# A change to a kernel

A Trainium2 kernel in Tile. Each change is traced through the code before it is run; then its result is given, and at the end why.

## The inputs

From the reference program:

~~~python
D_MODEL = 1024
BATCH = 1
SEQ = 256
DEPTH = 2
HEAD_DIM = 64
GRID_W = 64
Q_BLOCK = 128
EPS = 1e-6
NEG_BIG = -1e30
F_MIN = 1e-6
A_HEADS = 6
A_KV_HEADS = 2
ROPE_THETA = 10000.0
B_HEADS = 4
B_KEY_DIM = 64
B_CHUNK = 64
C_HEADS = 6
C_KV_HEADS = 2
C_BRANCHES = ((128, 1), (512, 4), (2048, 16))
D_FF = 2816
CONV_W = 3
A_W = A_HEADS * HEAD_DIM
B_W = B_HEADS * HEAD_DIM
B_K = B_HEADS * B_KEY_DIM
C_W = C_HEADS * HEAD_DIM
MIX_W = A_W + B_W + C_W
SPLITS = (A_W, A_KV_HEADS * HEAD_DIM, A_KV_HEADS * HEAD_DIM,
          B_K, B_K, B_K, B_W, B_W,
          C_W, C_KV_HEADS * HEAD_DIM, C_KV_HEADS * HEAD_DIM)
IN_W = sum(SPLITS)
CONV_CH = 512
CONV_K = 3
FOX_HEADS = 8
FOX_WIDTH = FOX_HEADS * HEAD_DIM
EVEN_IN = 3 * CONV_CH + 3 * FOX_WIDTH + FOX_HEADS
NSA_GROUPS = 4
NSA_HPG = 4
NSA_HEADS = NSA_GROUPS * NSA_HPG
NSA_WIDTH = NSA_HEADS * HEAD_DIM
NSA_KV = NSA_GROUPS * HEAD_DIM
CMP_LEN = 32
CMP_STRIDE = 16
SLC_LEN = 64
SLC_TOPN = 16
WINDOW = 512
SLC_QCHUNK = 16
def setup_inputs(seed=0):
    out = dict(first_inputs(seed))
    for name, value in second_inputs(seed + 1).items():
        if name != "x":
            out[name + "_2"] = value
    return out
def setup_inputs(seed=0):
    import zlib
    import numpy as np
    out = dict(_drawn_inputs(seed))
    spreads = {}
    factors = {'norm_g': 4.089,
     'a_q_norm': 8.0,
     'a_k_norm': 8.0,
     'b_out_norm': 8.0,
     'c_q_norm': 8.0,
     'c_k_norm': 8.0,
     'conv_b': 5.767,
     'ada_b_2': 5.015,
     'norm_g_2': 2.739,
     'even_q_g_2': 56.248,
     'even_k_g_2': 56.525,
     'odd_b_gate_2': 64.0,
     'odd_q_g_2': 47.817,
     'odd_k_g_2': 43.206,
     'odd_cmp_pos_2': 50.295,
     'rel_table_2': 26.28,
     'even_b_f_2': 30.912,
     'odd_cmp_w1_2': 3.312,
     'odd_cmp_w2_2': 2.738,
     'peer_w_q_2': 3.102,
     'peer_keys_2': 3.149,
     'peer_u_2': 3.807,
     'peer_v_2': 3.122}
    for name, (base, spread) in spreads.items():
        noise = np.random.default_rng([zlib.crc32(name.encode()), seed]).standard_normal(out[name].shape)
        drawn = base * np.exp(spread * noise) if base else spread * noise
        out[name] = jnp.asarray(drawn.astype(out[name].dtype))
    for name, factor in factors.items():
        out[name] = (out[name] * factor).astype(out[name].dtype)
    return out
~~~

## The kernel

This version passes the check below. Parts that the changes do not touch are left out, as marked.

~~~python
from contextlib import ExitStack
import math
import numpy as np
import concourse.bass as bass
import concourse.tile as tile
from concourse import mybir
from concourse.masks import make_identity
F32 = mybir.dt.float32
F32R = mybir.dt.float32r
BF16 = mybir.dt.bfloat16
I32 = mybir.dt.int32
U32 = mybir.dt.uint32
U8 = mybir.dt.uint8
AF = mybir.ActivationFunctionType
OP = mybir.AluOpType
AX = mybir.AxisListType
PSUM = bass.MemoryType.PSUM
S = 256
D = 1024
NCH = 8
EPS = 1e-6
NEG = -1e30
NFF = 22
NE = 128
NH = 112
J_TOP = 72
J_W0 = 38
# ... lines 28 to 33 stand in the diff
    return np.ascontiguousarray(
        w.reshape(K // 128, 128, N // 128, 128).transpose(2, 1, 0, 3)
    ).reshape(N // 128, 128, (K // 128) * 128)
def _rows(w, per):
    K, N = w.shape
    return np.ascontiguousarray(
        w.reshape(K // 128 // per, per, 128, N).transpose(0, 2, 1, 3)
    ).reshape(K // 128 // per, 128, per * N)
def _cols(v):
    return v.reshape(-1, 128).T
def _hd(w, o, h):
    return w[:, o + 64 * h : o + 64 * h + 64]
def _dup(g):
    return np.concatenate([g, g])[:, None]
def _pad(v):
    out = np.zeros((128, 1), np.float32)
    out[: v.shape[0], 0] = v
    return out
def _first_w_in(w):
    parts = []
    for h in range(4):
        parts += [_hd(w, 896, h), _hd(w, 1152, h)]
    parts += [w[:, 640:896], w[:, 1664:1920]]
    for c in range(3):
        parts += [_hd(w, 0, c), _hd(w, 0, 3 + c)]
    parts += [w[:, 384:512]]
    for c in range(3):
        parts += [_hd(w, 1920, c), _hd(w, 1920, 3 + c)]
    parts += [w[:, 2304:2432]]
    v = np.concatenate([w[:, 512:640], w[:, 1408:1664], w[:, 2432:2560]], axis=1)
    return _blocks(np.concatenate(parts, axis=1)), _rows(v, 2)
def _first_w_out(w):
    parts = []
    for o in (0, 640):
        for c in range(3):
            parts += [w[o + 64 * c : o + 64 * c + 64], w[o + 64 * (3 + c) : o + 64 * (3 + c) + 64]]
    parts.append(w[384:640])
# ... lines 71 to 76 left out
def _even_w_in(w):
    parts = [w[:, 1536:2048], w[:, 2048:2560]]
    for j in range(4):
        for o in (512, 1024, 0):
            parts.append(w[:, o + j * 128 : o + j * 128 + 128])
# ... lines 82 to 87 left out
def _odd_w_in(w):
    parts = [w[:, 1024:1280], w[:, 1280:1536], w[:, 1536:1792], w[:, 2048:2304]]
    for h in _NSA_HEADS:
        parts.append(_hd(w, 0, h))
# ... lines 92 to 99 left out
def _vectors(i):
    cols = []
    at = [0]
    def put(name, a):
        a = np.ascontiguousarray(a, dtype=np.float32)
        assert a.shape[0] == 128
        VEC[name] = (at[0], a.shape[1])
        at[0] += a.shape[1]
        cols.append(a)
# ... lines 109 to 121 left out
    VEC["split"] = (at[0], 0)
    for l in range(2):
# ... lines 124 to 126 left out
        if l == 0:
            VEC["split"] = (VEC["split"][0], at[0])
# ... lines 129 to 140 left out
def _constants():
    c = {}
    sel = np.zeros((128, 12, 32), np.float32)
    for ch in range(12):
        sel[:64, ch, 2 * ch] = 1
        sel[64:, ch, 2 * ch + 1] = 1
    c["c_sel"] = sel.reshape(128, 384)
    c["c_selT"] = np.ascontiguousarray(sel.transpose(2, 1, 0)).reshape(32, 1536)
# ... lines 149 to 172 left out
    for lv in range(7):
        m = 1 << lv
        same = (a[:, None] // (2 * m)) == (a[None, :] // (2 * m))
        masks.append(same & ((a[:, None] // m) != (a[None, :] // m)))
# ... lines 177 to 185 left out
    oh = np.zeros((33, 384), np.float32)
    for k in range(384):
        if dist[k] >= 0:
            oh[bucket[k], k] = 1
        else:
            oh[32, k] = NEG
    c["c_rel"] = oh
# ... lines 193 to 199 left out
def _arrays(i):
    a = {}
    a["xT"] = np.ascontiguousarray(i["x"][0].T.reshape(8, 128, S).transpose(1, 0, 2)).reshape(128, 8 * S)
    a["c1"] = i["c"]
    a["c2"] = i["c_2"]
    for l in range(2):
        a[f"ada{l}"] = _ada(i["w_ada"][l])
        a[f"win{l}"], a[f"wv{l}"] = _first_w_in(i["w_in"][l])
        a[f"wout{l}"] = _first_w_out(i["w_out"][l])
        a[f"wup{l}"] = _ffn_up(i["w_up"][l])
        a[f"wdn{l}"] = _blocks(i["w_down"][l])
        a[f"ada{2 + l}"] = _ada(i["ada_w_2"][l])
        a[f"pwq{l}"] = _blocks(i["peer_w_q_2"][l])
        keys = i["peer_keys_2"][l]
        kt = np.zeros((128, 256), np.float32)
        kt[:64, :128] = keys[0].T
        kt[64:, 128:] = keys[1].T
        a[f"pk{l}"] = kt
        u = i["peer_u_2"][l].reshape(128, 128, 8, 128)
        a[f"pu{l}"] = np.ascontiguousarray(u.transpose(1, 3, 2, 0)).reshape(128, 128, 1024)
        a[f"pv{l}"] = np.ascontiguousarray(i["peer_v_2"][l].reshape(128, 128, 1024).transpose(1, 0, 2))
    a["ewin"], a["ewv"], a["ewf"] = _even_w_in(i["even_w_in_2"][0])
    a["ewout"] = _blocks(i["even_w_out_2"][0])
    a["owin"], a["owv"], a["owg"] = _odd_w_in(i["odd_w_in_2"][0])
    a["owout"] = _odd_w_out(i["odd_w_out_2"][0])
    w1 = i["odd_cmp_w1_2"][0].reshape(2, 16, 128, 64)
    a["ocw1"] = np.ascontiguousarray(w1.transpose(2, 0, 1, 3)).reshape(128, 2048)
    a["ocw2"] = np.ascontiguousarray(i["odd_cmp_w2_2"][0].transpose(1, 0, 2)).reshape(64, 128)
    a["rel"] = i["rel_table_2"]
    a["vecs"] = _vectors(i)
    a.update(_constants())
    return {k: np.ascontiguousarray(v) for k, v in a.items()}
class Prog:
    def __init__(self, tc, A, out, first=0, last=8):
        self.tc, self.nc, self.A, self.out = tc, tc.nc, A, out
        self.first, self.last = first, last
# ... lines 236 to 241 stand in the diff
        kw = {}
        if space is not None:
            kw["space"] = space
        if side is not None:
            kw["side"] = side
        return self.tc.tile_pool(name=name, bufs=bufs, reuse_waits="tile", **kw)
    def vec(self, name, k=None):
# ... lines 249 to 259 stand in the diff
        if (l // 2, self.wn) not in self.csil:
            t = self.csp.tile([128, 1024], F32, name="csil", tag="csil", bufs=1)
            nc.sync.dma_start(t, self.A[f"c{l // 2 + 1}"].to_broadcast([128, 1024]))
            nc.scalar.activation(t, t, AF.Silu)
            self.csil[l // 2, self.wn] = t
        if o == 0:
            self.mods[l] = self.cp.tile([128, 48], F32, name=f"mod{l}")
        raw = self.load(self.A[f"ada{l}"][o], [128, 1024])
        nc.vector.tensor_tensor_reduce(
            out=raw, in0=raw, in1=self.csil[l // 2, self.wn], scale=1.0, scalar=0.0,
            op0=OP.mult, op1=OP.add, accum_out=self.mods[l][:, o : o + 1])
    def need(self, l, k):
        while self.ada and self.ada[0] < (l, 8 * k + 8):
            self.ada_step()
    def split(self, raw, shape, tag="w"):
        nc = self.nc
        hi = self.wp.tile(shape, F32R, name="whi", tag="whi", bufs=self.wbufs[1])
        lo = self.wp.tile(shape, F32R, name="wlo", tag="wlo", bufs=self.wbufs[1])
        nc.scalar.copy(hi, raw)
        nc.vector.tensor_sub(lo, raw, hi)
        return hi, lo
    def weights(self, es, raw, parts):
        self.wn += 1
        self.wbufs = (raw, parts)
        self.wp = self.csp = es.enter_context(self.pool(name=f"wts{self.wn}", bufs=2))
    def load(self, src, shape):
        raw = self.wp.tile(shape, F32, name="raw", tag="raw", bufs=self.wbufs[0])
        self.nc.sync.dma_start(raw, src)
        return raw
    def psum(self, es, mm, att=0):
        self.pn = getattr(self, "pn", 0) + 1
        self.mm = es.enter_context(self.pool(name=f"mm{self.pn}", bufs=mm, space=PSUM))
        if att:
            self.at = es.enter_context(self.pool(name=f"at{self.pn}", bufs=att, space=PSUM))
    def bank(self):
        return self.mm.tile([128, 512], F32, name="mm", tag="mm")
    def bank2(self):
        return self.bank().rearrange("p (a b)->p a b", a=2)
    def behind(self, ins, prev):
        if prev is not None:
            self.tc.add_manual_dep(ins.ins, prev.ins.name,
                                   mybir.DependencyInfo(mybir.DependencyClass.NoSync, mybir.DependencyReason.DATA),
                                   reason="groups of one bank")
    def mm3(self, ps, w, x, start, stop):
        nc = self.nc
        (wh, wl), (xh, xl) = w, x
        a = nc.tensor.matmul(ps, wh, xh, start=start, stop=False)
        nc.tensor.matmul(ps, wh, xl, start=False, stop=False)
        return a, nc.tensor.matmul(ps, wl, xh, start=False, stop=stop)
    def gemm(self, w, blocks, x, consume, kc=8, early=False):
        blocks = list(blocks)
        if early and self.pre is not None:
            n = min(EARLY, len(blocks))
            self.gemm_early(w, blocks[:n], consume)
            blocks = blocks[n:]
        for b in blocks:
            p = self.bank()[:, 0:S]
            self.gemm_block(p, w, b, x, kc)
            consume(b, p)
    def gemm_block(self, p, w, b, x, kc):
        k = 0
        while k < kc:
            kn = min(8, kc - k)
            raw = self.load(w[b][:, k * 128 : (k + kn) * 128].rearrange("p (k n)->p k n", n=128), [128, kn, 128])
            wh, wl = self.split(raw, [128, kn, 128])
            for q in range(kn):
# ... lines 326 to 332 stand in the diff
        for b in blocks:
            p = self.bank()
            self.gemm_block(p[:, 0 : S + 2], w, b, xa, 8)
            t = self.sq.tile([128, S + 2], F32, name="ev", tag="ev", bufs=2)
            nc.vector.tensor_mul(t[:, 0:S], p[:, 0:S], y)
            nc.scalar.copy(t[:, S : S + 2], p[:, S : S + 2])
            nc.scalar.activation(t[:, 0:S], t[:, 0:S], AF.Identity, bias=t[:, S : S + 1])
            consume(b, t[:, 0:S])
    def gemm_v(self, w, hi, lo, V):
        nc = self.nc
        ps = [self.bank() for _ in range(2)]
        for i in range(4):
            raw = self.load(w[i].rearrange("p (k n)->p k n", n=512), [128, 2, 512])
            wh, wl = self.split(raw, [128, 2, 512])
            for q in range(2):
                k = 2 * i + q
# ... lines 349 to 355 stand in the diff
        self.mm3(ps, w, x, start, stop)
    def rsqrt(self, pool, src, P, N, inv_n, tag):
        nc = self.nc
        t = pool.tile([128, 3, N], F32, name=tag, tag=tag)
        v, y, u = (t[:P, k, :] for k in range(3))
        nc.scalar.activation(y, src, AF.Abs_reciprocal_sqrt, bias=self.eps[:P, 0:1], scale=inv_n)
        nc.vector.tensor_scalar(out=v, in0=src, scalar1=inv_n, scalar2=EPS, op0=OP.mult, op1=OP.add)
        nc.vector.scalar_tensor_tensor(out=u, in0=y, scalar=-0.5, in1=y, op0=OP.mult, op1=OP.mult)
        nc.vector.tensor_mul(u, u, v)
        nc.vector.scalar_tensor_tensor(out=y, in0=u, scalar=1.5, in1=y, op0=OP.add, op1=OP.mult)
        return y
    def open_scratch(self):
        self.ns = ExitStack()
        self.nn = getattr(self, "nn", 0) + 1
        self.sq = self.ns.enter_context(self.pool(name=f"np{self.nn}", bufs=1, side="right"))
        self.pairs[1] = tuple(self.sq.tile([128, NCH, S + 2], F32R, name=f"pair1{c}") for c in "hl")
    def close_scratch(self):
        self.ns.close()
    def open_x(self, es, src):
        self.xn = getattr(self, "xn", 0) + 1
        xp = es.enter_context(self.pool(name=f"x{self.xn}", bufs=1, side="right"))
        self.X = xp.tile([128, NCH, S], F32, name="X")
        self.nc.scalar.dma_start(self.X, src.rearrange("p (c t)->p c t", c=NCH))
    def mod_part(self, l, k):
        nc = self.nc
        self.need(l, k)
        t = self.cp.tile([128, 8], F32, name=f"mp{l}{k}")
        nc.vector.tensor_add(t, self.mods[l][:, 8 * k : 8 * k + 8], self.vec(f"ada_b{l}")[:, 8 * k : 8 * k + 8])
        if k in (1, 4):
            nc.vector.scalar_tensor_tensor(out=t, in0=t, scalar=1.0, in1=self.vec(f"ng{l}{k // 4}"),
                                           op0=OP.add, op1=OP.mult)
        return t
    def pair(self, n):
        hi, lo = self.pairs[n]
        return hi[:, :, 0:S], lo[:, :, 0:S]
    def prepare(self, l, which):
        nc = self.nc
# ... lines 393 to 398 left out
        ps = self.ssp.tile([128, 512], F32, name="ss", tag="ss")
        self.ahead = (a, b, ps[:, 0:S], (hi, lo))
    def square(self, c):
        nc = self.nc
        sq = self.sq.tile([128, S], F32, name="sq", tag="sq", bufs=2)
        nc.scalar.activation(sq, self.X[:, c, :], AF.Square)
        nc.tensor.matmul(self.ahead[2], self.ones, sq, start=(c == 0), stop=(c == NCH - 1))
    def norm(self, l, which):
        nc = self.nc
        first = self.ahead is None
        if first:
            a = self.mod_part(l, 1 + 3 * which)
            b = self.mod_part(l, 0 + 3 * which)
            ps = self.ssp.tile([128, 512], F32, name="ss", tag="ss")
# ... lines 413 to 415 left out
        a, b, ss, xa = self.ahead
        self.ahead = None
        y = self.rsqrt(self.sq, ss, 128, S, 1.0 / D, "rs")
        hi, lo = self.h = self.pair(1 - which)
        for c in range(NCH):
            t = self.sq.tile([128, S], F32, name="sq", tag="sq", bufs=2)
# ... lines 422 to 427 left out
    def residual(self, gate, nxt=None):
        nc = self.nc
        if nxt is not None:
            self.prepare(*nxt)
        def consume(b, p):
            x = self.X[:, b, :]
            nc.vector.scalar_tensor_tensor(out=x, in0=p, scalar=gate[:, b : b + 1], in1=x, op0=OP.mult, op1=OP.add)
            if nxt is not None:
# ... lines 436 to 439 left out
                self.square(b)
        return consume
    def selectors(self, pool, n, nh):
        self.sel = pool.tile([128, n, nh], F32, name="sel")
        self.selT = pool.tile([nh, n, 128], F32, name="selT")
        self.nc.scalar.dma_start(self.sel, self.A["c_sel"].rearrange("p (a b)->p a b", b=32)[:, 0:n, 0:nh])
        self.nc.scalar.dma_start(self.selT, self.A["c_selT"].rearrange("p (a b)->p a b", b=128)[0:nh, 0:n, :])
    def head_ss(self, nh):
        ps = self.ssp.tile([128, 512], F32, name="ss", tag="ss")
        return ps[:nh, 0:S]
    def head_bc(self, rstd, nh, c):
        ps = self.mi.tile([128, 512], F32, name="mi", tag="mi")
        self.nc.tensor.matmul(ps[:, 0:S], self.selT[:nh, c, :], rstd, start=True, stop=True)
        return ps[:, 0:S]
    def probs_T(self, pool, P0, P1, causal):
        nc = self.nc
        pt = self.mi.tile([128, 2, S], F32, name="mi", tag="mi")
        T = pool.tile([128, 2, S], F32, name="PT", tag="PT", bufs=2)
        nc.tensor.transpose(pt[:, 0, 0:128], P0[:, 0:128], self.ident)
        nc.tensor.transpose(pt[:, 0, 128:256], P1[:, 0:128], self.ident)
        if not causal:
            nc.tensor.transpose(pt[:, 1, 0:128], P0[:, 128:256], self.ident)
        nc.tensor.transpose(pt[:, 1, 128:256], P1[:, 128:256], self.ident)
        if causal:
            nc.scalar.copy(T.rearrange("p a b->p (a b)")[:, 0:256], pt.rearrange("p a b->p (a b)")[:, 0:256])
            nc.scalar.copy(T[:, 1, 128:256], pt[:, 1, 128:256])
        else:
            nc.scalar.copy(T, pt)
        return T
    def split_o(self, p, hi, lo, c):
        nc = self.nc
        nc.scalar.copy(hi[:, c, :], p)
        nc.vector.tensor_sub(lo[:, c, :], p, hi[:, c, :])
    def mixers(self, l):
        tc, nc, A = self.tc, self.nc, self.A
        self.norm(l, 0)
# ... lines 476 to 482 stand in the diff
            nc.scalar.dma_start(rope, A["c_rope"].rearrange("p (a b)->p a b", a=2))
            nc.scalar.dma_start(dil, A["c_dil"].rearrange("p (a b)->p a b", a=6))
            levf = wk.tile([128, 8, 128], F32, name="Kt", tag="Kt")
            nc.scalar.dma_start(levf, A["c_lev"].rearrange("p (a b)->p a b", a=8))
            nc.gpsimd.tensor_copy(lev, levf)
            f = big.tile([128, 4, S], F32, name="f")
            q = big.tile([128, 4, S], F32, name="q")
# ... lines 490 to 496 stand in the diff
                if b < 4:
                    nc.scalar.activation(f[:, b, :], p, AF.Sigmoid)
                elif b < 6:
                    for e in range(2):
                        h = 2 * (b - 4) + e
                        src = p[64 * e : 64 * e + 64, :]
                        nc.scalar.copy(q[0:64, h, :], src)
                        nc.vector.tensor_copy(q[64:128, h, :], src)
                elif b < 8:
                    nc.scalar.activation(g[:, b - 6, :], p, AF.Silu)
                else:
                    c = b - 8
                    s = (self.vec(f"aqg{l}") if c < 3 else self.vec(f"akg{l}") if c == 3 else
                         cg if c < 7 else self.vec(f"ckg{l}"))
# ... lines 511 to 538 stand in the diff
                        kT = qg[off : off + 64, q0 + 3, :]
                        sp = self.at.tile([128, 2, S], F32, name="s", tag="s")
                        Pm = wk.tile([128, 2, S], F32, name="P", tag="P")
                        st = wk.tile([128, 8], F32, name="st", tag="st")
                        for qb in range(2):
                            nc.tensor.matmul(sp[:, qb, :], qT[:, qb * 128 : qb * 128 + 128], kT, start=True, stop=True)
                        if mixer == 0:
                            nc.vector.tensor_reduce(out=st[:, 0:2], in_=sp, op=OP.max, axis=AX.X)
                            nc.vector.tensor_scalar(out=st[:, 2:4], in0=st[:, 0:2], scalar1=-0.125, scalar2=None, op0=OP.mult)
                            for qb in range(2):
                                nc.scalar.activation(Pm[:, qb, :], sp[:, qb, :], AF.Exp, bias=st[:, 2 + qb : 3 + qb],
                                                     scale=0.125, accum_out=st[:, 4 + qb : 5 + qb])
                        else:
                            for qb in range(2):
                                nc.vector.tensor_tensor_reduce(
                                    out=Pm[:, qb, :], in0=sp[:, qb, :], in1=dil[:, h, 128 - 128 * qb : 384 - 128 * qb],
                                    scale=1.0, scalar=NEG, op0=OP.add, op1=OP.max, accum_out=st[:, qb : qb + 1])
                            nc.vector.tensor_scalar(out=st[:, 2:4], in0=st[:, 0:2], scalar1=-1.0, scalar2=None, op0=OP.mult)
                            for qb in range(2):
                                nc.scalar.activation(Pm[:, qb, :], Pm[:, qb, :], AF.Exp, bias=st[:, 2 + qb : 3 + qb],
                                                     accum_out=st[:, 4 + qb : 5 + qb])
                        nc.vector.reciprocal(st[:, 6:8], st[:, 4:6])
                        for qb in range(2):
                            nc.vector.tensor_scalar(out=Pm[:, qb, :], in0=Pm[:, qb, :], scalar1=st[:, 6 + qb : 7 + qb],
                                                    scalar2=None, op0=OP.mult)
                        T = self.probs_T(wk, Pm[:, 0, :], Pm[:, 1, :], False)
                        for kb in range(2):
# ... lines 566 to 571 stand in the diff
        nc = self.nc
        lb, oml = self.lower[l]
        if l > 0:
            for h in range(4):
                nc.vector.tensor_scalar(out=f[:, h, :], in0=f[:, h, :], scalar1=oml[:, h : h + 1],
                                        scalar2=lb[:, h : h + 1], op0=OP.mult, op1=OP.add)
        nc.vector.tensor_scalar(out=f, in0=f, scalar1=1e-6, scalar2=None, op0=OP.max)
        lo_, up = slice(0, 64), slice(64, 128)
        pre = big.tile([128, 4, S], F32, name="pre")
        suf = big.tile([128, 4, S], F32, name="suf")
        tots = [big.tile([128, 1024], F32, name="tot0"), big.tile([128, 512], F32, name="tot1")]
        kg = wk.tile([128, 4, S], F32, name="Kt", tag="Kt")
        flat = lambda a: a.rearrange("p h t->p (h t)")
        nc.scalar.activation(tots[0], flat(f), AF.Ln)
        nc.vector.tensor_scalar(out=f, in0=f, scalar1=-1.0, scalar2=1.0, op0=OP.mult, op1=OP.add)
        nc.vector.tensor_scalar(out=kg, in0=f, scalar1=1.2e-38, scalar2=None, op0=OP.max)
        nc.scalar.activation(pre[up], kg[up], AF.Ln)
        nc.scalar.activation(suf[lo_], kg[lo_], AF.Ln)
        nc.scalar.copy(flat(pre)[lo_], tots[0][lo_])
        nc.scalar.copy(flat(suf)[up], tots[0][up])
        at = big.tile([128, 2, 4, S], F32, name="attn")
        nc.gpsimd.memset(at, 0.0)
        Qs = [big.tile([128, 4, S], F32, name=f"Qt{i}") for i in range(2)]
        for t in Qs:
            nc.gpsimd.memset(t, 0.0)
        def score(Kt, Qt, lv):
            for sb in range(2):
                t = slice(sb * 128, sb * 128 + 128)
                ps = self.mi.tile([128, 4, 128], F32, name="mi", tag="mi")
                for h in range(4):
                    nc.tensor.matmul(ps[:, h, :], Kt[:, h, t], Qt[:, h, t], start=True, stop=True)
# ... lines 603 to 608 stand in the diff
            tot = tots[lv % 2][:, 0 : 2 * nb].rearrange("p (b two)->p b two", two=2)
            G = wk.tile([128, nb, m], F32, name="G", tag="G")
            Qt = Qs[lv % 2]
            Kt = wk.tile([128, 4, S], F32, name="Kt", tag="Kt")
            nc.gpsimd.memset(half(Kt, 1)[lo_], 0.0)
            nc.gpsimd.memset(half(Kt, 0)[up], 0.0)
            nc.scalar.activation(G[lo_], half(pre, 1)[lo_], AF.Exp)
            nc.scalar.activation(G[up], half(suf, 0)[up], AF.Exp)
            nc.scalar.activation(half(Kt, 0)[lo_], half(suf, 0)[lo_], AF.Exp)
            nc.scalar.activation(half(Kt, 1)[up], half(pre, 1)[up], AF.Exp)
            nc.vector.tensor_mul(half(Qt, 1)[lo_], half(q, 1)[lo_], G[lo_])
            nc.vector.tensor_mul(half(Qt, 0)[up], half(q, 0)[up], G[up])
            if lv < 7:
                nc.vector.tensor_add(half(pre, 1), half(pre, 1), tot[:, :, 0:1].to_broadcast([128, nb, m]))
                nc.vector.tensor_add(half(suf, 0), half(suf, 0), tot[:, :, 1:2].to_broadcast([128, nb, m]))
                nc.vector.tensor_add(tots[(lv + 1) % 2][:, 0:nb].unsqueeze(2), tot[:, :, 0:1], tot[:, :, 1:2])
                score(Kt, Qt, lv + 1)
            else:
                for sb, r in ((0, lo_), (1, up)):
                    ts = slice(sb * 128, sb * 128 + 128)
                    tt = slice(128 - sb * 128, 256 - sb * 128)
                    ps = self.mi.tile([128, 4, 128], F32, name="mi", tag="mi")
# ... lines 631 to 637 stand in the diff
            for e in range(2):
                h = 2 * c + e
                for sb in range(2):
                    nc.tensor.matmul(o[64 * e : 64 * e + 64, :], V[:, sb, 128 + 64 * h : 192 + 64 * h], at[:, sb, h, :],
# ... lines 642 to 653 stand in the diff
    def ffn(self, l):
        tc, nc, A = self.tc, self.nc, self.A
        self.norm(l, 1)
        with ExitStack() as es:
            big = es.enter_context(self.pool(name=f"ffn{l}", bufs=1))
            wk = es.enter_context(self.pool(name=f"fwk{l}", bufs=2))
            ah = big.tile([128, NFF, S], F32R, name="ah")
            al = big.tile([128, NFF, S], F32R, name="al")
            cw = [self.vec(f"cw{l}{k}") for k in range(3)]
            cb = self.vec(f"cb{l}")
            ys = {}
            def consume(b, p):
                j, e = b // 2, b % 2
                k = j + NFF * e
                y = wk.tile([128, S], F32, name="y", tag=f"y{e}")
                nc.scalar.activation(y, p, AF.Identity, scale=cw[1][:, k : k + 1], bias=cb[:, k : k + 1])
                nc.vector.scalar_tensor_tensor(out=y[:, 1:S], in0=p[:, 0 : S - 1], scalar=cw[0][:, k : k + 1],
                                               in1=y[:, 1:S], op0=OP.mult, op1=OP.add)
                nc.vector.scalar_tensor_tensor(out=y[:, 0 : S - 1], in0=p[:, 1:S], scalar=cw[2][:, k : k + 1],
                                               in1=y[:, 0 : S - 1], op0=OP.mult, op1=OP.add)
                ys[e] = y
                if e == 1:
                    a = ys[0]
                    nc.scalar.activation(a, a, AF.Silu)
                    nc.vector.tensor_mul(y, y, a)
                    nc.scalar.copy(ah[:, j, :], y)
                    nc.vector.tensor_sub(al[:, j, :], y, ah[:, j, :])
            self.gemm(A[f"wup{l}"], range(2 * NFF), self.h, consume, early=True)
            gate = self.mod_part(l, 5)
            self.gemm(A[f"wdn{l}"], range(8), (ah, al), self.residual(gate, (l + 1, 0) if l + 1 < self.last / 2 else None), kc=NFF)
    def even(self):
        tc, nc, A = self.tc, self.nc, self.A
        l = 2
        self.norm(l, 0)
        with ExitStack() as es:
            big = es.enter_context(self.pool(name="ev", bufs=1))
            wk = es.enter_context(self.pool(name="evw", bufs=2))
            self.selectors(big, 12, 24)
# ... lines 692 to 695 left out
            qg = big.tile([128, 8, S], F32, name="qg")
            V = big.tile([128, 2, 512], F32, name="V")
            oh, ol = self.pair(0)
            qs = big.tile([128, 1], F32, name="qs")
            nc.vector.tensor_scalar(out=qs, in0=self.vec("eqg"), scalar1=0.125, scalar2=None, op0=OP.mult)
            ss = self.head_ss(16)
            cu = {}
            def consume(b, p):
                if b < 8:
                    sq = wk.tile([128, S], F32, name="hsq", tag="hsq")
                    nc.scalar.activation(sq, p, AF.Square)
                    nc.scalar.activation(qg[:, b, :], p, AF.Copy, scale=(qs if b < 4 else self.vec("ekg")))
                    nc.tensor.matmul(ss, self.sel[:, b, 0:16], sq, start=(b == 0), stop=(b == 7))
# ... lines 709 to 724 left out
                else:
                    y = cu[1]
                    nc.vector.tensor_mul(y, y, p)
                    nc.scalar.copy(oh[:, j, :], y)
                    nc.vector.tensor_sub(ol[:, j, :], y, oh[:, j, :])
            self.gemm(A["ewin"], range(8), self.h, consume, early=True)
            self.forget_gates(big, L2, R2)
            self.gemm_v(A["ewv"], *self.h, V)
            self.gemm(A["ewin"], range(8, 20), self.h, consume)
            rstd = self.rsqrt(big, ss, 16, S, 1.0 / 64, "rsh")
            for c in range(8):
                bc = self.head_bc(rstd, 16, c)
                nc.vector.tensor_mul(qg[:, c, :], qg[:, c, :], bc)
            for c in range(4):
                o = self.at.tile([128, S], F32, name="o", tag="o")
                for hf in range(2):
                    off = 64 * hf
                    h = 2 * c + hf
                    qT = qg[off : off + 64, c, :]
                    kT = qg[off : off + 64, 4 + c, :]
                    sp = self.at.tile([128, 2, S], F32, name="s", tag="s")
# ... lines 746 to 769 left out
                    nc.tensor.matmul(o[off : off + 64, :], V[:, 0, 64 * h : 64 * h + 64], T[:, 0, :], start=True, stop=False)
                    nc.tensor.matmul(o[off : off + 64, 128:256], V[:, 1, 64 * h : 64 * h + 64], T[:, 1, 128:256],
                                     start=False, stop=True)
                self.split_o(o, oh, ol, 4 + c)
            gate = self.mod_part(l, 2)
            self.gemm(A["ewout"], range(8), (oh, ol), self.residual(gate, (l, 1) if self.last > 5 else None))
    def forget_gates(self, big, L2, R2):
        nc, A = self.nc, self.A
# ... lines 778 to 811 left out
    def odd(self):
        tc, nc, A = self.tc, self.nc, self.A
        l = 3
        self.norm(l, 0)
        with ExitStack() as es:
            big = es.enter_context(self.pool(name="od", bufs=1))
            wk = es.enter_context(self.pool(name="odw", bufs=2))
            self.selectors(big, 12, 24)
# ... lines 820 to 825 left out
            ps = self.mi.tile([128, 512], F32, name="mi", tag="mi")
# ... lines 827 to 830 left out
            with self.pool(name="odfl", bufs=1) as fp:
                flip = fp.tile([128, 128], F32, name="flip")
                nc.scalar.dma_start(flip, A["c_flip"])
                for k in range(8):
# ... lines 835 to 837 left out
                    ps = self.mi.tile([128, 512], F32, name="mi", tag="mi")
# ... lines 839 to 850 left out
            qg = big.tile([128, 8, S], F32, name="qg")
            V = big.tile([128, 2, 512], F32, name="V")
            oh, ol = self.pair(0)
            qs = big.tile([128, 1], F32, name="qs")
            nc.vector.tensor_scalar(out=qs, in0=self.vec("oqg"), scalar1=0.125, scalar2=None, op0=OP.mult)
            ss = self.head_ss(24)
            dst = [(ks, 0, "okg1"), (ks, 1, "okg1"), (kw, 0, "okg2"), (kw, 1, "okg2")]
            def consume(b, p):
# ... lines 859 to 867 left out
                sq = wk.tile([128, S], F32, name="hsq", tag="hsq")
                nc.scalar.activation(sq, p, AF.Square)
# ... lines 870 to 872 left out
                else:
                    nc.scalar.activation(qg[:, n - 4, :], p, AF.Copy, scale=qs)
                nc.tensor.matmul(ss, self.sel[:, n, 0:24], sq, start=(n == 0), stop=(n == 11))
            self.gemm(A["owin"], range(16), self.h, consume, early=True)
# ... lines 877 to 888 left out
            ps = self.mi.tile([128, 512], F32, name="mi", tag="mi")
# ... lines 890 to 893 left out
            self.gemm_v(A["owv"], *self.h, V)
            vcx = big.tile([128, 4, 4, 64], F32, name="vcx")
            nc.gpsimd.memset(vcx, 0.0)
            for kv in range(2):
                ps = self.mi.tile([128, 512], F32, name="mi", tag="mi")
                hp = ps[0:64, 0:60]
                for c in range(16):
                    bl = wk.tile([128, 4, 15], F32, name="bl", tag="bl")
                    src = kk[kv][:, :, bass.DynSlice(2 * c, 15, step=16)]
# ... lines 903 to 908 left out
                if kv == 0:
                    p2 = self.mi.tile([128, 512], F32, name="mi", tag="mi")
# ... lines 911 to 915 left out
                    p3 = self.mi.tile([128, 512], F32, name="mi", tag="mi")
                    nc.tensor.matmul(p3[0:64, 0:64], self.ones[0:64, 0:64], sqp, start=True, stop=True)
                    rc = self.rsqrt(wk, p3[0:64, 0:64], 64, 64, 1.0 / 64, "rsc")
# ... lines 919 to 921 left out
                else:
                    for gi in range(4):
                        p2 = self.mi.tile([128, 512], F32, name="mi", tag="mi")
# ... lines 925 to 927 left out
            rstd = self.rsqrt(big, ss, 24, S, 1.0 / 64, "rsh")
            for n in range(12):
                bc = self.head_bc(rstd, 24, n)
                t = dst[n][0][:, dst[n][1], :] if n < 4 else qg[:, n - 4, :]
                nc.vector.tensor_mul(t, t, bc)
            ncm = (7, 15)
            for c8 in range(8):
                o = self.at.tile([128, S], F32, name="o", tag="o")
                for hf in range(2):
# ... lines 937 to 942 left out
                    qT = qg[r, c8, :]
# ... lines 944 to 948 left out
                    for qb in range(2):
# ... lines 950 to 952 left out
                        sa = self.at.tile([128, 2, S], F32, name="s", tag="s").rearrange("p a b->p (a b)")
                        nc.tensor.matmul(sa[:, 0:n], qT[:, t], ks[r, gc, 0:n], start=True, stop=True)
                        nc.tensor.matmul(sa[:, 256 : 256 + n], qT[:, t], kw[r, gc, 0:n], start=True, stop=True)
                        sc = self.mi.tile([128, 512], F32, name="mi", tag="mi")
                        nc.tensor.matmul(sc[:, 0:16], qT[:, t], kcn[r, gc, :], start=True, stop=True)
                        bias = strip[:, h, S - n :]
                        cb = strip[:, h, bass.DynSlice(159 - 128 * qb, nn, step=16)]
# ... lines 960 to 985 left out
                    pt = self.mi.tile([128, 2, S], F32, name="mi", tag="mi")
# ... lines 987 to 991 left out
                    for i, T in ((0, Ts), (1, Tw)):
                        vo = 256 * i + 64 * gi
                        nc.tensor.matmul(o[r, :], V[:, 0, vo : vo + 64], T[:, 0, :], start=False, stop=False)
                        nc.tensor.matmul(o[r, 128:256], V[:, 1, vo : vo + 64], T[:, 1, 128:256], start=False, stop=(i == 1))
                self.split_o(o, oh, ol, c8)
            gate = self.mod_part(l, 2)
            self.gemm(A["owout"], range(8), (oh, ol), self.residual(gate, (l, 1) if self.last > 7 else None))
    def peer(self, i):
        tc, nc, A = self.tc, self.nc, self.A
        l = 2 + i
        self.norm(l, 1)
        with ExitStack() as es:
            tail = es.enter_context(self.pool(name=f"pt{i}", bufs=1)).tile([128, NE - NH, S], F32, name="tail")
            q = tail[:, 0:8, :]
            def consume(b, p):
                nc.scalar.copy(q[:, b, :], p)
            self.gemm(A[f"pwq{i}"], range(8), self.h, consume, early=True)
# ... lines 1009 to 1013 left out
            wk = es2.enter_context(self.pool(name=f"pw{i}", bufs=1, side="right"))
# ... lines 1015 to 1018 left out
            def pieces(j0, j1):
                out = []
                if j0 < min(j1, NH):
                    out.append((H[:, j0 : min(j1, NH), :], j0, min(j1, NH)))
                if max(j0, NH) < j1:
                    out.append((tail[:, max(j0, NH) - NH : j1 - NH, :], max(j0, NH), j1))
# ... lines 1025 to 1030 left out
            def scatter(t0, n):
                ps = self.mi.tile([128, 4, 128], F32, name="mi", tag="mi")
# ... lines 1033 to 1049 left out
            for j in range(NE):
# ... lines 1051 to 1060 left out
                while tasks and spent < n_top * (j + 1) / J_TOP:
                    cost, task = tasks.pop(0)
# ... lines 1063 to 1072 left out
                while T < min(ready, S * (j - J_W0) / (NE - 2.0 - J_W0)):
                    scatter(T, j + 1 if j % 2 == 1 else j)
                    T += 4
            while T < S:
# ... lines 1077 to 1079 left out
            with ExitStack() as es3:
# ... lines 1081 to 1083 left out
                self.pace = 0.5
                acc = [self.bank2() for _ in range(4)]
                for j in range(NE):
# ... lines 1087 to 1099 left out
                    self.background()
                gate = self.mod_part(l, 5)
                self.sq = wk
# ... lines 1103 to 1105 left out
    def topk_tasks(self, i, big, wk, q, keys, ijg):
# ... lines 1107 to 1116 left out
        def heads(tb, h):
            def f():
                ps = self.mi.tile([128, 512], F32, name="mi", tag="mi")
# ... lines 1120 to 1155 left out
        def finish(tb):
# ... lines 1157 to 1162 left out
            ps = self.mi.tile([128, 512], F32, name="mi", tag="mi")
# ... lines 1164 to 1169 left out
        for tb in range(2):
            out += [(4.2, heads(tb, h)) for h in range(8)]
            out.append((1.0, lambda tb=tb: index(tb)))
            out += [(2.0, lambda p=p, hh=hh: lookup(p, hh)) for p in range(2) for hh in range(4)]
            out.append((0.8, lambda tb=tb: finish(tb)))
# ... lines 1175 to 1196 left out
    def build(self):
        tc, nc, A = self.tc, self.nc, self.A
        with ExitStack() as es:
            self.cp = es.enter_context(self.pool(name="const", bufs=1))
            self.mi = es.enter_context(self.pool(name="mi", bufs=2, space=PSUM))
            self.ssp = es.enter_context(self.pool(name="ss", bufs=1, space=PSUM))
# ... lines 1203 to 1225 left out
            for st in range(self.first, self.last):
                if vs is None or st == 4:
                    if vs is not None:
# ... lines 1229 to 1237 left out
                with ExitStack() as ws:
                    self.weights(ws, *WBUFS[st])
                    self.psum(ws, *BANKS[st])
                    self.pace = PACE[st]
# ... lines 1242 to 1254 left out
    A = {}
# ... lines 1256 to 1258 left out
        A[name] = nc.dram_tensor(n, a.shape, mybir.dt.from_np(a.dtype), kind="ExternalInput").ap()
# ... lines 1260 to 1266 left out
~~~

## The check

Each version is built for the chip and then run in the instruction-level simulator with its race detector on. The run must end, and the outputs must be finite and agree with the reference within bounds. A version can fail by a data race, a semaphore race, a deadlock, NaN or inf, wrong values, a read of memory that it has not written, or a refusal by the build. The simulator fills memory that was never written with NaN and refuses most reads of bytes that still belong to an earlier tile. Tile gives a tile its slot at its first write; tiles of one tag take their slots in the order in which the code first writes them, while other ready work may be reordered; a deadlock over slots is found when the kernel is built.

## Change 1, to the kernel above

~~~diff
--- before.py
+++ after.py
@@ -28,6 +28,7 @@
 EARLY = 4
 BANKS = [(3, 1), (5, 0)] * 2 + [(3, 1), (5, 0)] * 2
 WBUFS = [(5, 4), (8, 6), (5, 4), (8, 6), (5, 4), (4, 3), (5, 4), (4, 3)]
+DRAIN = [1.0, 1.0]
 PACE = [1.2, 0.55, 1.2, 0.55, 1.0, 0.0, 0.0, 0.0]
 def _blocks(w):
     K, N = w.shape
@@ -236,6 +237,7 @@
         self.wn = 0
         self.ada = []
         self.due, self.pace = 0.0, 0.0
+        self.side, self.turn, self.spin = [], 0.0, 0.0
         self.pre = None
         self.ahead = None
     def pool(self, name, bufs, space=None, side=None):
@@ -249,11 +251,33 @@
         o, n = VEC[name]
         o -= self.vec0
         return self.vecs[:, o : o + n] if k is None else self.vecs[:, o + k : o + k + 1]
-    def background(self):
-        self.due += self.pace
+    def background(self, pace=None):
+        self.due += self.pace if pace is None else pace
         while self.due >= 1.0 and self.ada:
             self.due -= 1.0
             self.ada_step()
+    def between(self):
+        self.background()
+        self.turn += self.spin
+        while self.turn >= 1.0 and self.side:
+            self.turn -= 1.0
+            self.step()
+    def beside(self, gens, spin):
+        self.side += gens
+        self.turn, self.spin = 0.0, spin
+    def step(self):
+        g = self.side[0]
+        try:
+            next(g)
+        except StopIteration:
+            self.side.pop(0)
+    def drain(self, pace=0.0):
+        while self.side:
+            n = len(self.side)
+            self.step()
+            self.background(pace)
+            if len(self.side) == n:
+                self.side.append(self.side.pop(0))
     def ada_step(self):
         nc = self.nc
         l, o = self.ada.pop(0)
@@ -326,7 +350,7 @@
                 self.mm3(p, (wh[:, q, :], wl[:, q, :]), (x[0][:, k + q, :], x[1][:, k + q, :]),
                          k + q == 0, k + q == kc - 1)
             k += kn
-            self.background()
+            self.between()
     def gemm_early(self, w, blocks, consume):
         nc = self.nc
         xa, y = self.pre
@@ -349,7 +373,7 @@
                 for tb in range(2):
                     t = slice(tb * 128, tb * 128 + 128)
                     self.mm3r(ps[tb], (hi[:, k, t], lo[:, k, t]), (wh[:, q, :], wl[:, q, :]), k == 0, k == 7)
-            self.background()
+            self.between()
         for tb in range(2):
             nc.scalar.copy(V[:, tb, :], ps[tb])
     def mm3r(self, ps, w, x, start, stop):
@@ -476,7 +500,7 @@
         with ExitStack() as es:
             big = es.enter_context(self.pool(name=f"mix{l}", bufs=1))
             wk = es.enter_context(self.pool(name=f"mwk{l}", bufs=2))
-            self.selectors(big, 8, 16)
+            self.selectors(big, 4, 8)
             rope = big.tile([128, 2, S], F32, name="rope")
             dil = big.tile([128, 6, 384], F32, name="dil")
             lev = big.tile([128, 8, 128], U8, name="lev")
@@ -490,7 +514,7 @@
             g = big.tile([128, 2, S], F32, name="g")
             qg = big.tile([128, 8, S], F32, name="qg")
             V = big.tile([128, 2, 512], F32, name="V")
-            ss = self.head_ss(16)
+            ss = {}
             cg = big.tile([128, 1], F32, name="cg")
             nc.vector.tensor_scalar(out=cg, in0=self.vec(f"cqg{l}"), scalar1=0.125, scalar2=None, op0=OP.mult)
             def consume(b, p):
@@ -511,28 +535,31 @@
                     sq = wk.tile([128, S], F32, name="hsq", tag="hsq")
                     nc.scalar.activation(sq, p, AF.Square)
                     nc.scalar.activation(qg[:, c, :], p, AF.Copy, scale=s)
-                    nc.tensor.matmul(ss, self.sel[:, c, 0:16], sq, start=(c == 0), stop=(c == 7))
-            self.gemm(A[f"win{l}"], range(16), self.h, consume, early=True)
-            self.gemm_v(A[f"wv{l}"], *self.h, V)
+                    if c % 4 == 0:
+                        ss[c // 4] = self.head_ss(8)
+                    nc.tensor.matmul(ss[c // 4], self.sel[:, c % 4, :], sq, start=(c % 4 == 0), stop=(c % 4 == 3))
             oh, ol = self.pair(0)
-            rstd = self.rsqrt(wk, ss, 16, S, 1.0 / 64, "Kt")
-            swap = list(range(16, 32)) + list(range(16))
-            for c in range(8):
-                bc = self.head_bc(rstd, 16, c)
-                if c < 4:
-                    sh = wk.tile([128, S], F32, name="rsh", tag="rsh")
-                    nc.vector.stream_shuffle(sh, qg[:, c, :], swap)
-                    nc.gpsimd.tensor_mul(sh, sh, rope[:, 1, :])
-                    nc.vector.tensor_mul(qg[:, c, :], qg[:, c, :], rope[:, 0, :])
-                    nc.vector.tensor_add(qg[:, c, :], qg[:, c, :], sh)
-                nc.vector.tensor_mul(qg[:, c, :], qg[:, c, :], bc)
-            self.hgrn(l, big, wk, f, q, g, V, lev, oh, ol)
-            for mixer in range(2):
+            def attend(mixer):
                 q0 = 4 * mixer
                 vo = 384 * mixer
+                rstd = self.rsqrt(wk, ss[mixer], 8, S, 1.0 / 64, "Kt")
+                swap = list(range(16, 32)) + list(range(16))
+                for n in (3, 0, 1, 2):
+                    c = q0 + n
+                    bc = self.head_bc(rstd, 8, n)
+                    if mixer == 0:
+                        sh = wk.tile([128, S], F32, name="rsh", tag="rsh")
+                        nc.vector.stream_shuffle(sh, qg[:, c, :], swap)
+                        nc.gpsimd.tensor_mul(sh, sh, rope[:, 1, :])
+                        nc.vector.tensor_mul(qg[:, c, :], qg[:, c, :], rope[:, 0, :])
+                        nc.vector.tensor_add(qg[:, c, :], qg[:, c, :], sh)
+                    nc.vector.tensor_mul(qg[:, c, :], qg[:, c, :], bc)
+                    if n == 0:
+                        yield
                 for c in range(3):
                     o = self.at.tile([128, S], F32, name="o", tag="o")
                     for hf in range(2):
+                        yield
                         off = 64 * hf
                         h = 3 * hf + c
                         qT = qg[off : off + 64, q0 + c, :]
@@ -566,6 +593,15 @@
                             nc.tensor.matmul(o[off : off + 64, :], V[:, kb, vo + off : vo + off + 64], T[:, kb, :],
                                              start=(kb == 0), stop=(kb == 1))
                     self.split_o(o, oh, ol, 3 * mixer + c)
+            w = A[f"win{l}"]
+            self.gemm(w, range(8, 12), self.h, consume, early=True)
+            self.gemm_v(A[f"wv{l}"], *self.h, V)
+            self.beside([attend(0)], 0.8)
+            self.gemm(w, range(0, 8), self.h, consume)
+            self.beside([self.hgrn(l, big, wk, f, q, g, V, lev, oh, ol)], 1.0)
+            self.gemm(w, range(12, 16), self.h, consume)
+            self.beside([attend(1)], 0.0)
+            self.drain(DRAIN[l])
             gate = self.mod_part(l, 2)
             self.gemm(A[f"wout{l}"], range(8), (oh, ol), self.residual(gate, (l, 1) if self.last > 2 * l + 1 else None))
     def hgrn(self, l, big, wk, f, q, g, V, lev, oh, ol):
@@ -603,6 +639,7 @@
                 nc.vector.copy_predicated(at[:, sb, :, t], lev[:, lv : lv + 1, :].to_broadcast([128, 4, 128]), ps)
         score(f, q, 0)
         for lv in range(8):
+            yield
             m = 1 << lv
             nb = 1024 // (2 * m)
             half = lambda a, e: flat(a).rearrange("p (b two m)->p b two m", two=2, m=m)[:, :, e, :]
@@ -631,7 +668,8 @@
                     for h in range(4):
                         nc.tensor.matmul(ps[:, h, :], Kt[r, h, ts], Qt[r, h, tt], start=True, stop=True)
                     nc.scalar.copy(at[:, sb, :, tt], ps)
-        ss = self.head_ss(4)
+        yield
+        ss = self.head_ss(8)
         oc = wk.tile([128, 2, S], F32, name="oc", tag="oc", bufs=1)
         for c in range(2):
             o = self.at.tile([128, S], F32, name="o", tag="o")
@@ -642,12 +680,12 @@
                                      start=(sb == 0), stop=(sb == 1))
             sq = wk.tile([128, S], F32, name="hsq", tag="hsq")
             nc.scalar.activation(sq, o, AF.Square)
-            nc.tensor.matmul(ss, self.sel[:, c, 0:4], sq, start=(c == 0), stop=(c == 1))
+            nc.tensor.matmul(ss, self.sel[:, c, :], sq, start=(c == 0), stop=(c == 1))
             nc.vector.scalar_tensor_tensor(out=oc[:, c, :], in0=o, scalar=self.vec(f"bog{l}"), in1=g[:, c, :],
                                            op0=OP.mult, op1=OP.mult)
-        rstd = self.rsqrt(wk, ss, 4, S, 1.0 / 64, "Kt")
+        rstd = self.rsqrt(wk, ss, 8, S, 1.0 / 64, "Kt")
         for c in range(2):
-            bc = self.head_bc(rstd, 4, c)
+            bc = self.head_bc(rstd, 8, c)
             nc.vector.tensor_mul(oc[:, c, :], oc[:, c, :], bc)
             nc.scalar.copy(oh[:, 6 + c, :], oc[:, c, :])
             nc.vector.tensor_sub(ol[:, 6 + c, :], oc[:, c, :], oh[:, 6 + c, :])
~~~

### Trace

**Step 1. The hunks in order.**
- `DRAIN = [1.0, 1.0]`: pace of `ada_step` during `drain`.
- `self.side, self.turn, self.spin`: generator queue.
- `background(pace)`, `between`, `beside`, `step`, `drain`: trace order only.
- `gemm_block` and `gemm_v` call `between()`.
- `selectors(big, 4, 8)`: `sel` [128,4,8], `selT` [8,4,128].
- `ss = {}`: two `head_ss(8)` tiles, tag "ss", pool `ssp` with `bufs=1`.
- `attend(mixer)`: `rsqrt` on tag "Kt", `head_bc` on "mi", "rsh", "o", "s", with yields.
- New order: blocks 8-11 early, `gemm_v`, 0-7, 12-15, `drain`.
- `hgrn`: a yield per level, a yield before `head_ss(8)`, widths 4 to 8.

**Step 2. Selectors.** `sel[:64, ch, 2*ch] = 1` and `sel[64:, ch, 2*ch+1] = 1`; for ch 0..3 the columns are 0..7, inside the slice `[:, 0:n, 0:nh]`. In `hgrn`, c = 0, 1 fill rows 0-3 and write zeros to rows 4-7. `rsqrt` adds `eps` there, and `selT[:8, c, :]` has zeros in those rows. All values stay finite.

**Step 3. Length of each generator.** `attend`: call 1 runs `rsqrt`, n = 3, n = 0, then yields. Call 2 runs n = 1, 2, the `o` tile of c = 0, and yields. Calls 3-8 each run one head; call 8 ends with StopIteration. Total 8. `hgrn`: call 1 runs the preamble and `score(f, q, 0)`; calls 2-9 run lv 0..7; call 10 runs the tail. Total 10.

**Step 4. Blocks 8-11 and `gemm_v`.** `self.side` is empty and `spin` is 0.0 here, also in layer 1 (`beside([attend(1)], 0.0)` was last). `ss[0]` is written at c = 0..3, `V` completely, both before `attend(0)` starts. The vectors for c < 3 and c == 3 are unchanged.

**Step 5. `gemm(w, range(0, 8))`, spin 0.8.** With kc = 8 `between` runs once per block, before `consume(b, p)`. `turn` after block 0: 0.8. Block 1: 1.6, step, 0.6. Block 2: 1.4, step, 0.4. Block 3: 1.2, step, 0.2. Block 4: about 1.0.

Does rounding decide block 4? With a = fl(0.8), slightly above 0.8: 2a and 2a−1 are exact. 3a−1 rounds in [1,2). a = 7205759403792794·2^-53, so 3a−1 = 12610078956637390·2^-53, even and exact. 4a−2 = 10808639105689192·2^-53, exact. 5a−3 = 9007199254740994·2^-53, above 1.0, so the step fires. Block 5: 0.8, none. Blocks 6 and 7 fire. Six steps in all; had block 4 missed, block 5 would fire and the count would still be six. `attend(0)` has calls 7 and 8 left.

**Step 6. `gemm(w, range(12, 16))`, spin 1.0.** `side = [attend(0), hgrn]`, and `step` takes `side[0]`.
- Block 12: `attend(0)` call 7; then `consume` writes `ss[1]` first (c = 4).
- Block 13: call 8, StopIteration, pop.
- Block 14: `hgrn` call 1. It reads `f` and `q`, all consumed in blocks 0-5.
- Block 15: `hgrn` call 2 (lv 0); `consume` closes `ss[1]` at c = 7.

May `ss[1]` take the single slot? The readers of `ss[0]` are the two in `rsqrt`, traced in call 1, long before.

**Step 7. `drain`.** `side = [hgrn, attend(1)]`, rotating after each step. Order: H3 (lv 1), A1, H4 (lv 2), A2, H5, A3, H6, A4, H7, A5, H8 (lv 6), A6, H9 (lv 7), A7, H10 (tail), A8.

**Step 8. Tag "Kt", pool `wk`, `bufs=2`.** A tile living across a yield: `rstd` of `attend`, written in call 1, last read by `head_bc` in call 2.
- Mixer 0: `levf` holds one slot until `tensor_copy(lev, levf)`; `rstd` takes the other; no other "Kt" write comes before call 2.
- Mixer 1: Kt(lv 1) in H3, `rstd` in A1, Kt(lv 2) in H4, last `rstd` read in A2. Kt(lv 2) needs the slot of Kt(lv 1), whose readers in `score(Kt, Qt, lv + 1)` lie inside H3. Kt(lv 3) comes in H5, after A2.

At most two are live at once. The yield at `if n == 0` is crossed once.

**Step 9. Tag "o", `BANKS` (3, 1), one slot.** In `attend`, `o` is named before a yield but first written in the head after it. For mixer 1: A3 writes o(c=0) with hf 0; A4 does hf 1 and `split_o`; A5 and A6 do c = 1; A7 writes o(c=2) with hf 0; A8 does hf 1 and `split_o(o, oh, ol, 3 * mixer + c)`.

Between A7 and A8 stands H10, which runs `o = self.at.tile([128, S], F32, name="o", tag="o")` twice and writes each by matmul. Is the count right? H9 runs lv 7 and stops at the added `yield` before `ss = self.head_ss(8)`. A7: call 2 stopped before head (0,0), so calls 3..8 are (0,0), (0,1), (1,0), (1,1), (2,0), (2,1); call 7 is (2,0). The count holds. If `hgrn` had started one block earlier or later the tail would fall after A6 or A8; step 5 fixes six steps, so it falls after A7.

**Step 10. Is that a cycle?** First writes of tag "o" follow code order: attend o(c=2), `hgrn` o(0), `hgrn` o(1). The `hgrn` tiles need the slot that attend o(c=2) holds until `split_o` in A8. No later "o" tile is required by A8, so the question is what else A8 needs. A8 first-writes tiles "s", "P", "st", "PT" and, in `probs_T`, `pt = self.mi.tile(..., tag="mi")`. H10, traced earlier, first-writes two "mi" tiles in `bc = self.head_bc(rstd, 8, c)`. Tiles of one tag are first written in code order, so `pt` of A8 comes after both. The chain:
- `head_bc` reads `rstd`, which reads `ss`, which reads `sq`, which reads `hgrn`'s `o`.
- `hgrn`'s `o` needs the slot released by `split_o` in A8.
- `split_o` reads the hf 1 matmuls, which read `T`, copied from `pt`.
- `pt` is written only after the `head_bc` tiles.

The cycle is closed through tags "o" and "mi", regardless of how other ready work is reordered. The pool is `self.pool(name=f"at{self.pn}", bufs=att, space=PSUM)` with `att` = 1 and no `bufs` on the tile.

**Step 11. Remaining places.** `hgrn`'s `head_ss(8)` follows A1's reads of `ss[1]`. `oh, ol = self.pair(0)` are written by `split_o` during blocks 0-7, which read `self.h = self.pair(1 - which)`, pair 1. Whether `self.pre` aliases pair 0 lies in lines left out; its use ends with blocks 8-11. The two `o` groups start on partitions 0-63 and 64-127, different quadrants, so neither `start` clears the other's bits. `background(1.0)` in `drain` adds `tensor_tensor_reduce` on "raw" tiles that are read at once. No new SBUF tile of size is added.

**Step 12. Weighing.** Selectors, "ss" and "Kt" close. The single "o" slot is held across H10, and the tag order of "mi" puts the release behind H10's own results. This is certain on every schedule and is met in layer 0 while the kernel is built, before any simulated access. The forecast is a deadlock over slots found at build.

Verdict before the run: it deadlocks (chance of passing: 7 in 100).

### Result

The version deadlocked.

~~~text
DeadlockException: Deadlock detected!
Tile o_1532 (needed by I-1533, InstMatmult from kernel.py::679) is waiting for a slot of tag 'o' (without tag= or offset=, a tile's tag is its name) of pool 'at1' (bufs=1); all of that tag's slots are held by o_1476.
Tile mm_1729 (needed by I-1736, InstMatmult from kernel.py::330) is waiting for a slot of tag 'mm' (without tag= or offset=, a tile's tag is its name) of pool 'mm1' (bufs=3); all of that tag's slots are held by mm_1606, mm_1649, mm_1689.
Tile whi_1772 (needed by I-1774, InstTensorCopy from kernel.py::302) is waiting for a slot of tag 'whi' (without tag= or offset=, a tile's tag is its name) of pool 'wts1' (bufs=4); all of that tag's slots are held by whi_1609, whi_1652, whi_1692, whi_1732.
If the tiles on a line above must be live at the same time, raise bufs= for their tag or give some of them another tag.
  line 1300, in kernel: with tile.TileContext(nc) as tc:
~~~

## Trying a fix

Step 10 of the trace found this cycle. `o_1476` is mixer 1's third `o`; `o_1532`, needed at kernel.py::679, is the first `o` of the `hgrn` tail. The `mm_1729` and `whi_1772` lines are later work queued behind it. The tail needs a slot outside tag "o".

~~~diff
--- before.py
+++ after.py
@@ -673,5 +673,5 @@
         oc = wk.tile([128, 2, S], F32, name="oc", tag="oc", bufs=1)
         for c in range(2):
-            o = self.at.tile([128, S], F32, name="o", tag="o")
+            o = self.at.tile([128, S], F32, name="o", tag="s")
             for e in range(2):
                 h = 2 * c + e
~~~

Tag "s" is never live across a yield: A7 has read its `sp` before H10, and A8's `sp` waits only for the `hgrn` outputs to be read by `sq` and `oc`. Neither reader needs A8, so the cycle opens. The slot already holds 512 floats per partition, so PSUM stays at eight banks. The remaining risk is a fault that the deadlock hid, in the moved blocks or in left-out lines. Chance of passing: 88 in 100.

The patched version passed the check.

The pass confirms that the slot cycle through tag "o" is gone and that no second fault stood behind it in the check; the patched version was not run on a chip. The patch cures the fault and keeps the interleaving. It adds an order: the tail's `o` tiles wait for A7's `sp`, and A8's `sp` waits for them. No other printed place has the slip, since `attend(0)` ends before `hgrn` starts.

## Why change 1 failed

The rule that decides the case comes from the check: tiles of one tag are first written in the order of the code. A tile held across a `yield` therefore cannot be released by work that must write a tile of another tag after the waiter's results. The message names only the slot wait; the closing edge through "mi" is read from the code. Before the change `hgrn` ran whole before the attention loop, so no `o` was live across it.

On a chip. The build stops while the instructions are being ordered, so no program exists and nothing reaches a chip.

The trace in hindsight. The forecast of the trace was right, and steps 9 and 10 decided it.

The side remark of step 9 is true: "If `hgrn` had started one block earlier or later the tail would fall after A6 or A8". One block earlier, the tail follows A6. One block later, `drain` starts at H2, eight `hgrn` calls stand before the tail there, and `attend(1)` ends at A8, before the tail. The recount supports the counts 8, 10 and six.

Step 11 rested on left-out lines for `self.pre`. The pass of the patched version bears out, in the simulator, that doubt's harmless reading and the "Kt" and "ss" counts. The trace named no second fault, and none appeared.

To carry over. When generators are interleaved at trace time, list each tile that stays live across a yield and count the other writes of its tag in that gap against `bufs`. Where the slot is short, check whether the holder's release needs the waiter's results, a later tile of the same tag, or a tile of another tag that is first written after the waiter's results.
